# A change to a kernel

A Trainium2 kernel in raw Bass. Each change is traced through the code before it is run; then its result is given, and at the end why.

## The inputs

From the reference program:

~~~python
D_MODEL = 1024
BATCH = 1
SEQ = 512
DEPTH = 2
CHUNK = 64
Q_BLOCK = 128
D_MIX = D_MODEL
MLA_HEADS = 8
QK_NOPE = 64
QK_ROPE = 32
V_DIM = 64
Q_LORA = 256
KV_LORA = 128
ROPE_THETA = 10000.0
SGU_GROUPS = 4
SGU_GROUP_DIM = 64
SGU_WIDTH = SGU_GROUPS * SGU_GROUP_DIM
SGU_BLOCK = 128
LRU_HEADS = 4
LRU_HEAD_DIM = 64
LRU_WIDTH = LRU_HEADS * LRU_HEAD_DIM
CONV_W = 4
LRU_C = 8.0
D_IN = Q_LORA + KV_LORA + QK_ROPE + 2 * SGU_WIDTH + 2 * LRU_WIDTH
IN_SPLITS = (Q_LORA,
             Q_LORA + KV_LORA,
             Q_LORA + KV_LORA + QK_ROPE,
             Q_LORA + KV_LORA + QK_ROPE + SGU_WIDTH,
             Q_LORA + KV_LORA + QK_ROPE + 2 * SGU_WIDTH,
             Q_LORA + KV_LORA + QK_ROPE + 2 * SGU_WIDTH + LRU_WIDTH)
D_FF = 2816
N_EXPERTS = 8
TOP_K = 2
D_FF_EXPERT = 1408
N_DENSE = (DEPTH + 1) // 2
N_MOE = DEPTH // 2
NEG_INF = -1e30
kernel_name = "hybrid_mla_sgu_rglru_moe_trunk"
~~~

The reference program's inputs, by name, type and shape:

~~~text
x: float32 [1, 512, 1024]
c: float32 [1, 1024]
w_mod: float32 [2, 1024, 6144]
b_mod: float32 [2, 6144]
pre_mix_g: float32 [2, 1024]
post_mix_g: float32 [2, 1024]
w_in: float32 [2, 1024, 1440]
q_norm_g: float32 [2, 256]
w_uq: float32 [2, 256, 768]
kv_norm_g: float32 [2, 128]
w_ukv: float32 [2, 128, 1024]
sgu_ln_g: float32 [2, 256]
sgu_ln_b: float32 [2, 256]
sgu_w: float32 [2, 4, 128, 128]
sgu_b: float32 [2, 4, 128]
conv_w: float32 [2, 4, 256]
conv_b: float32 [2, 256]
lru_wa: float32 [2, 4, 64, 64]
lru_ba: float32 [2, 256]
lru_wx: float32 [2, 4, 64, 64]
lru_bx: float32 [2, 256]
lru_lambda: float32 [2, 256]
w_o: float32 [2, 1024, 1024]
pre_ffn_g: float32 [2, 1024]
post_ffn_g: float32 [2, 1024]
ffn_w_gate: float32 [1, 1024, 2816]
ffn_w_up: float32 [1, 1024, 2816]
ffn_w_down: float32 [1, 2816, 1024]
moe_router: float32 [1, 1024, 8]
moe_w_gate: float32 [1, 8, 1024, 1408]
moe_w_up: float32 [1, 8, 1024, 1408]
moe_w_down: float32 [1, 8, 1408, 1024]
~~~

## The kernel

This version passes the check below. Parts that the changes do not touch are left out, as marked.

~~~python
from contextlib import ExitStack
import numpy as np
import concourse.bass as bass
from concourse import mybir
F32 = mybir.dt.float32
F32R = mybir.dt.float32r
I32 = mybir.dt.int32
U32 = mybir.dt.uint32
ALU = mybir.AluOpType
ACT = mybir.ActivationFunctionType
AX = mybir.AxisListType
P = 128
L = 2
S = 512
T = S // P
D = 1024
KD = D // P
# ... lines 18 to 20 left out
QKR = QL + KVL + ROPE
SGU, LRU = 256, 256
NEG = -1e30
SCALE = (NOPE + ROPE) ** -0.5
FF, FFE, E = 2816, 1408, 8
NB = FFE // P
# ... lines 27 to 32 stand in the diff
SCORE_AT = ((5, 384), (6, 0), (5, 0), (4, 0))
SCORE_ORDER = (1, 0, 2, 3)
TURN_BANK = (3, 7)
EU = 4 * len(EW) + (NB + 1) // 2
def plan():
    units = []
    def mod(m):
        for kh in range(2):
# ... lines 41 to 45 left out
    for l in range(L):
        for part in range(3):
# ... lines 48 to 59 left out
        if l == 0:
            for g, blocks in enumerate(GROUPS):
# ... lines 62 to 66 left out
                step = 3 if len(blocks) == 6 else 4
# ... lines 68 to 76 left out
WEIGHTS = [r for r, u in enumerate(UNITS) if u[0] != "mod"]
MODS = [r for r, u in enumerate(UNITS) if u[0] == "mod"]
SB = len(WEIGHTS)
# ... lines 80 to 82 left out
def build(nc, a, out):
    with ExitStack() as ctx:
        base = 16512
        place = [base]
        def at(name, offset, shape, dt=F32):
            return nc.alloc_sbuf_tensor_at(name, shape, dt, offset=offset)
# ... lines 89 to 92 left out
        X_, RAW_, HT_, SPL_ = region(16384), region(32768), region(32768), region(49152)
        W_ = region(57856)
# ... lines 95 to 118 left out
        tmpm = at("tmpm", T1, [P, 2, D])
        act = at("act", W_, [P, 2, 6, S], F32R)
        yf = at("yf", W_ + 24576, [P, T, D])
        sgf = at("sgf", W_ + 40960, [P, 2, S])
        actf = at("actf", W_ + 45056, [P, 2, S])
# ... lines 124 to 139 stand in the diff
            small[0] += (n + 31) // 32 * 32
            return at(name, o, shape, dt)
        lg = little("lg", [P, T, E])
        mx8 = little("mx8", [P, T, 8])
# ... lines 144 to 160 stand in the diff
        gp = keep("gp", [P, 3, D])
        acc = keep("acc", [P, 2, 512])
        ident = keep("ident", [P, P])
        ones = keep("ones", [P, P])
        upper = keep("upper", [P, P])
# ... lines 166 to 190 left out
        sd = keep("sd", [P, 2, T])
        am = keep("am", [P, 2, 4, T])
        router = keep("router", [P, KD, E])
# ... lines 194 to 200 stand in the diff
        mraw_full = [sem(f"mraw_full{i}") for i in range(MRAWS)]
        mod_read, hi_ready, lo_ready, w_used, mod_ps, mod_out = map(sem, (
            "mod_read", "hi_ready", "lo_ready", "w_used", "mod_ps", "mod_out"))
        x_dma, c_dma, par_dma, lpar_dma, post_dma, zero_dma, out_dma = map(sem, (
            "x_dma", "c_dma", "par_dma", "lpar_dma", "post_dma", "zero_dma", "out_dma"))
        const_ready, cond_ready, sp_a, sp_b, sp_c, zeros_ready, zeros2_ready = map(sem, (
            "const_ready", "cond_ready", "sp_a", "sp_b", "sp_c", "zeros_ready", "zeros2_ready"))
        act_chain, dve_chain = sem("act_chain"), sem("dve_chain")
        rms_ready, xn_ready, xT_ps, hT_hi, hT_ready, x_upd, pss = map(sem, (
            "rms_ready", "xn_ready", "xT_ps", "hT_hi", "hT_ready", "x_upd", "pss"))
        za_ps, zb_ps, zc_ps, zq_cp, zuv_ready, zx_cp, zy_ready = map(sem, (
# ... lines 212 to 214 left out
        yT_hi, yT_ready = sem("yT_hi"), sem("yT_ready")
        xc_ready, gate_ps, gate_t, la_ready, ea_ready, lq_ready, lsq_ready, ylru = map(sem, (
            "xc_ready", "gate_ps", "gate_t", "la_ready", "ea_ready", "lq_ready", "lsq_ready", "ylru"))
        bd_ready, col_ps, col_ready, kr_ready, q_in, v2_ready = map(sem, (
            "bd_ready", "col_ps", "col_ready", "kr_ready", "q_in", "v2_ready"))
        qs_ready, zqn_ready, qkT_ps, att_in, v_ps, v_ready = map(sem, (
            "qs_ready", "zqn_ready", "qkT_ps", "att_in", "v_ps", "v_ready"))
        q_ps, k_ps, q_ev, k_ev, s_ps, nm_ready, exp_ready, pn_ready, pt_ps, pt_ev, o_ps = map(sem, (
            "q_ps", "k_ps", "q_ev", "k_ev", "s_ps", "nm_ready", "exp_ready", "pn_ready", "pt_ps", "pt_ev", "o_ps"))
        wo_ps, ye_free = sem("wo_ps"), sem("ye_free")
        gu_ps, silu_ready, act_mul, act_hi, act_ready, dn_ps, dn_ev = map(sem, (
# ... lines 226 to 235 stand in the diff
            if kind == "mod":
                return wmod[l, :, 4 * kh:4 * kh + 4, 512 * c:512 * c + 512], 4, 512
            if kind == "win":
                c0, w = ((QKR + 512, 512), (QKR, 512), (0, QKR))[c]
                return a["w_in"][l, 512 * kh:512 * kh + 512, c0:c0 + w].rearrange("(k p) n -> p k n", p=P), 4, w
# ... lines 241 to 245 left out
            n, f, step = l, c, kh
            return a["ffn_w_down"][0, P * f:P * (f + step), 512 * n:512 * n + 512].rearrange(
                "(k p) n -> p k n", p=P), step, 512
        def score(i):
            bank, c0 = SCORE_AT[i]
# ... lines 251 to 260 left out
        def _(eng):
            mods = weights = 0
            seen = []
            for r, u in enumerate(UNITS):
                if r >= RAWS:
                    kind, count = seen[r - RAWS]
# ... lines 267 to 276 left out
                if r == 0:
                    eng.dma_start(x[:], a["x"][0].rearrange("(t p) d -> p t d", p=P)).then_inc(x_dma, 16)
# ... lines 279 to 285 stand in the diff
                if j < 4 * len(EW):
                    c0, w = EW[j // 4]
                    name = "moe_w_gate" if j % 4 < 2 else "moe_w_up"
                    kh = j % 2
                    src = a[name][0][bass.ds(e, 1), 512 * kh:512 * kh + 512, c0:c0 + w].rearrange(
                        "a (k p) n -> p (a k) n", p=P)
                    dst = dst[:, 0:4 * w].rearrange("p (k n) -> p k n", k=4)
                else:
                    f = 2 * (j - 4 * len(EW))
                    k = min(2, NB - f)
                    src = a["moe_w_down"][0][bass.ds(e, 1), P * f:P * (f + k), :].rearrange(
                        "a (k p) n -> p (a k) n", p=P)
# ... lines 298 to 307 stand in the diff
                eng.wait_ge(x_upd, 3 * T + t + 1)
                eng.dma_start(out[0, P * t:P * t + P, :], x[:, t, :]).then_inc(out_dma, 16)
# ... lines 310 to 312 left out
        def _(eng):
            g = nc.gpsimd
            g.dma_start(cond[:, 0, :], a["c"][0].rearrange("(p k) -> p k", k=KD)).then_inc(c_dma, 16)
            g.dma_start(gp[:, 0, :], a["post_mix_g"][0:1, :].to_broadcast([P, D])).then_inc(post_dma, 16)
            g.dma_start(gp[:, 1, :], a["post_ffn_g"][0:1, :].to_broadcast([P, D])).then_inc(post_dma, 16)
            g.dma_start(gp[:, 2, :], a["post_ffn_g"][1:2, :].to_broadcast([P, D])).then_inc(post_dma, 16)
            g.memset(prow[:], 0.0).then_inc(zeros_ready, 1)
            eng.wait_ge(zeros_ready, 1)
            rows = [a["b_mod"].rearrange("l (k p) -> (l k) p", p=P)]
# ... lines 322 to 377 left out
            g.dma_start(gp[:, 0, :], a["post_mix_g"][1:2, :].to_broadcast([P, D])).then_inc(post_dma, 16)
            layer_params(1)
            sgu_mask(1)
            g.memset(gp[:, 1, :], 0.0).then_inc(zeros2_ready, 1)
# ... lines 382 to 388 stand in the diff
                for k in range(2):
# ... lines 390 to 413 stand in the diff
            def mm3(o, lhs, rhs, start, stop):
                (lh, ll), (rh, rl) = lhs, rhs
                mm(o, lh, rh, start=start, stop=False)
                mm(o, lh, rl, start=False, stop=False)
                return mm(o, ll, rh, start=False, stop=stop)
            def unit_of(s, k, w):
                v = spl[:, s % SPLS, :, 0:k * w].rearrange("p h (k n) -> p h k n", k=k)
                return lambda kk, c0, n: (v[:, 0, kk, c0:c0 + n], v[:, 1, kk, c0:c0 + n])
            def hi_lo(t, k, c0, n):
                return t[:, 0, k, c0:c0 + n], t[:, 1, k, c0:c0 + n]
            def tr(o, i):
                return nc.tensor.transpose(o, i, ident[:])
            def mod(m, bank):
# ... lines 427 to 431 left out
                if c // 2 in (2, 5):
                    mm(ps[:, bank, :], ones[:], v, start=True, stop=True, skip_group_check=True)
                    for q in range(4):
                        b = bmod[:, m // MODC, 4 * c + q:4 * c + q + 1].to_broadcast([P, P])
                        last = mm(ps[:, bank, P * q:P * q + P], b, ident[:], start=False, stop=True,
                                  skip_group_check=True)
# ... lines 438 to 614 left out
            def dense():
                s, m, downs = W_FF, 10, 0
                for g, blocks in enumerate(GROUPS):
# ... lines 618 to 644 left out
                    step = 3 if len(blocks) == 6 else 4
# ... lines 646 to 672 left out
                for t in range(T):
                    for n in range(2):
                        u = unit_of(s + n, step, 512)
                        if t == 0:
                            eng.wait_ge(lo_ready, s + n + 1)
# ... lines 678 to 682 left out
                        if t == 3:
                            last.then_inc(w_used, 1)
                        elif n == 1:
                            last.then_inc(dn_ps, 1)
# ... lines 687 to 754 stand in the diff
                last = tr(ps[0:P, 0, P * i:P * i + P], prow[:, i, :])
            last.then_inc(col_ps, 1)
# ... lines 757 to 773 left out
        def _(eng):
            A = nc.scalar.activation
            chain = [0]
            def link(ins):
                chain[0] += 1
                ins.then_inc(act_chain, 1)
                eng.wait_ge(act_chain, chain[0])
# ... lines 781 to 816 left out
            def mixer(l):
# ... lines 818 to 875 left out
                def turned(h, i):
                    n = HEADS * l + h
                    if h:
                        eng.wait_ge(o_ps, n)
                    eng.wait_ge(pt_ps, T * n + i + 1)
                    w = P * (i + 1)
                    A(pT[:, 0:i + 1, P * i:w], ps[:, TURN_BANK[i % 2], 0:w].rearrange("p (j q) -> p j q", j=i + 1),
                      ACT.Copy).then_inc(pt_ev, 1)
# ... lines 884 to 936 left out
                hi(s + 2)
            def experts():
# ... lines 939 to 990 stand in the diff
            eng.wait_ge(c_dma, 16)
            A(cond[:, 1, :], cond[:, 0, :], ACT.Silu).then_inc(cond_ready, 1)
            eng.wait_ge(const_ready, 1)
            eng.wait_ge(col_ps, 1)
            A(colp[:], ps[:, 0, 0:2 * P].rearrange("p (a b) -> p a b", a=2)[:, :, 0:96], ACT.Copy).then_inc(col_ready, 1)
            eng.wait_ge(col_ready, 1)
            link(A(sp[:, 0], lcol[:, 3], ACT.Abs))
            A(sp[:, 0], sp[:, 0], ACT.Exp, scale=-1.0).then_inc(sp_a, 1)
            eng.wait_ge(sp_b, 1)
            A(sp[:, 2], sp[:, 1], ACT.Ln).then_inc(sp_c, 1)
# ... lines 1001 to 1013 left out
        def _(eng):
            V = nc.vector
            chain = [0]
            def link(ins):
                chain[0] += 1
                ins.then_inc(dve_chain, 1)
                eng.wait_ge(dve_chain, chain[0])
            def after(ins, s, v):
                ins.then_inc(s, 1)
                eng.wait_ge(s, v)
# ... lines 1024 to 1029 left out
            def mod_half(m, kh):
# ... lines 1031 to 1035 left out
                for kk in range(4):
# ... lines 1037 to 1040 left out
                    else:
                        ins = V.scalar_tensor_tensor(out=v, in0=w, scalar=c, in1=v, op0=ALU.mult, op1=ALU.add)
# ... lines 1043 to 1049 left out
            def mod_evict(m, bank):
# ... lines 1051 to 1058 left out
                else:
                    k = slice(4 * half, 4 * half + 4)
                    dst = (modn if l else modc)[:, {0: 0, 1: 1, 3: 2, 4: 3}[kind], k]
                    ins = V.tensor_tensor(dst, ps[:, bank, 0:4], bmod[:, l, 4 * c:4 * c + 4], ALU.add)
                    if kind in (1, 4):
                        link(ins)
                        ins = V.scalar_tensor_tensor(out=dst, in0=dst, scalar=1.0, in1=gpre[:, kind // 4, l, k],
# ... lines 1066 to 1072 left out
            def post_tile(s, t, y, slot, tmp):
                eng.wait_ge(pss, T * s + t + 1)
                link(V.reciprocal(rinv[:, t:t + 1], rms[:, t:t + 1]))
                link(V.scalar_tensor_tensor(out=tmp[:, t % 2, :].rearrange("p (n c) -> p n c", n=2), in0=y,
                                            scalar=rinv[:, t:t + 1],
                                            in1=gp[:, slot, :].rearrange("p (n c) -> p n c", n=2),
                                            op0=ALU.mult, op1=ALU.mult))
                V.tensor_tensor(x[:, t, :], x[:, t, :], tmp[:, t % 2, :], ALU.add).then_inc(x_upd, 1)
# ... lines 1081 to 1095 left out
            def mixer(l):
# ... lines 1097 to 1113 left out
                for tap in range(3):
                    sh = 3 - tap
                    for j in range(2):
                        ins = V.scalar_tensor_tensor(out=lt[:, 0, j, sh:], in0=zxy[:, j, 0:S - sh],
# ... lines 1118 to 1156 left out
                for i, op in enumerate((ALU.mult, ALU.add)):
                    ins = V.tensor_tensor(v, v, lnrow[:, i:i + 1, :].to_broadcast([P, T, SGU]), op)
# ... lines 1159 to 1166 left out
                for g in range(4):
                    u = zuv[:, :, 64 * g:64 * g + 64]
                    o = ps[:, 5 + g // 2, 256 * (g % 2):256 * (g % 2) + 256].rearrange("p (t c) -> p t c", t=T)
                    ins = V.scalar_tensor_tensor(out=u, in0=o, scalar=sgub[:, l, g:g + 1], in1=u,
# ... lines 1171 to 1254 left out
            def dense():
# ... lines 1256 to 1300 left out
                for t in range(T + 2):
                    if t < T:
                        eng.wait_ge(*((dn_ps, 18 + t + 1) if t < 3 else (w_used, s + 2)))
                        o = yf[:, t, :].rearrange("p (n c) -> p n c", n=2)
                        V.tensor_tensor(o, ps[:, 2 * t:2 * t + 2, :], o, ALU.add).then_inc(dn_ev, 1)
                    if t == T - 1:
                        mod_evict(m - 1, 0)
                    if 1 <= t <= T:
                        eng.wait_ge(dn_ev, 24 + t)
                        post_tile(1, t - 1, yf[:, t - 1, :].rearrange("p (n c) -> p n c", n=2), 1, tmpf)
                    if t >= 2:
# ... lines 1312 to 1410 stand in the diff
            link(V.tensor_scalar(sp[:, 1], sp[:, 1], 1.0, None, ALU.subtract))
            link(V.tensor_scalar(sp[:, 3], sp[:, 1], 0.0, None, ALU.is_equal))
            link(V.tensor_tensor(sp[:, 1], sp[:, 1], sp[:, 3], ALU.add))
# ... lines 1414 to 1464 left out
~~~

## The check

Each version is built for the chip and then run in the instruction-level simulator with its race detector on. The run must end, and the outputs must be finite and agree with the reference within bounds. A version can fail by a data race, a semaphore race, a deadlock, NaN or inf, wrong values, a read of memory that it has not written, or a refusal by the build. The simulator fills memory that was never written with NaN and refuses most reads of bytes that still belong to an earlier tile. The race detector takes semaphore waits and drains, with what follows from them, as order. Queue order serves between TensorE's matmuls and transposes, except in the row-tile case below; on another engine it does not order a compute instruction's write after an earlier compute instruction's read, whatever the distance. It also counts as data races, when nothing orders them, two engines on one PSUM bank and 32-partition quadrant, reads included; two matmuls from different row tiles of one tiling mode into one bank and quadrant; and two Pool instructions in which different Q7 cores both read or both write the same 16 partitions, the cores being counted from each operand's start partition. A wait on an engine's compute instruction covers its earlier compute instructions. Most reads of SBUF or PSUM bytes last written under another tensor's name are refused, padding included.

## Change 1, to the kernel above

~~~diff
--- before.py
+++ after.py
@@ -27,6 +27,7 @@
 UNIT = 2048
 RAWS, SPLS, MRAWS = 4, 3, 6
 MAXT = 16
+MAXI, MAX2 = 12, 7
 MODC = 6 * D // 512
 GROUPS = [list(range(0, 6)), list(range(6, 12)), list(range(12, 18)), list(range(18, 22))]
 EW = [(0, 512), (512, 512), (1024, 384)]
@@ -124,16 +125,17 @@
         tmpf = at("tmpf", W_ + 49152, [P, 2, D])
         mraw = at("mraw", RAW_, [P, MRAWS, UNIT])
         hTf = at("hTf", HT_, [P, KD, S])
-        xgT = at("xgT", HT_ + 16384, [P, 2, KD, P], F32R)
+        xgT = [at(f"xgT{b}", HT_ + 16384 + 8192 * b, [P, 2, KD, P], F32R) for b in range(2)]
         yg = at("yg", HT_, [P, T, 2, D])
-        xg = at("xg", W_, [P, D])
-        acte = at("acte", W_ + 4096, [P, FFE])
-        sge = at("sge", W_ + 9728, [P, 512])
-        ye = at("ye", W_ + 11776, [P, D])
-        aT = at("aT", W_ + 35328, [P, 2, NB, P], F32R)
-        xfull = at("xfull", W_ + 46592, [P, KD, P])
+        lgt = at("lgt", W_ + 42496, [P, S])
+        xg = [at(f"xg{b}", W_ + 18944 * b, [P, D]) for b in range(2)]
+        acte = [at(f"acte{b}", W_ + 4096 + 2048 * b, [P, 512]) for b in range(2)]
+        sge = [at(f"sge{b}", W_ + 8192 + 2048 * b, [P, 512]) for b in range(2)]
+        ye = [at(f"ye{b}", W_ + 23040 + 4096 * b, [P, D]) for b in range(2)]
+        aT = [at(f"aT{b}", W_ + 31232 + 11264 * b, [P, 2, NB, P], F32R) for b in range(2)]
+        xfull = at("xfull", W_ + 53760, [P, KD, P])
         ym = at("ym", W_ + 18944, [P, T, D])
-        small = [W_ + 15872]
+        small = [W_ + 12288]
         def little(name, shape, dt=F32):
             n = int(np.prod(shape[1:])) * 4
             o = small[0]
@@ -144,17 +146,26 @@
         ix8 = little("ix8", [P, T, 8], U32)
         ixf = little("ixf", [P, T, 8])
         oh = little("oh", [P, 2, T, E])
-        msk = little("msk", [P, T, E])
+        msk = little("msk", [P, T + 1, E])
         gpos = little("gpos", [P, T, E])
         prod = little("prod", [P, 2, T, E])
         slf = little("slf", [P, 2, T])
         sli = little("sli", [P, 2, T], I32)
         gt = little("gt", [P, 2, T])
         ge = little("ge", [P, 2, T])
-        tl = little("tl", [P, 3, E])
-        cmp_ = little("cmp", [P, MAXT, E])
-        etf = little("etf", [P, 1 + MAXT])
-        eti = little("eti", [P, 1 + MAXT], I32)
+        cnt = little("cnt", [P, E])
+        above = little("above", [P, T, E])
+        pairs = little("pairs", [P, 2, E])
+        ends = little("ends", [P, 2, E])
+        starts = little("starts", [P, 2, E])
+        limit = little("limit", [P, E])
+        first = little("first", [P, E])
+        jump = little("jump", [P, E])
+        beyond = little("beyond", [P, T, E])
+        cmp_ = little("cmp", [P, 2, MAXT, E])
+        owner = little("owner", [P, 2, MAXT])
+        etf = little("etf", [P, 2 + MAXT])
+        eti = little("eti", [P, 2 + MAXT], I32)
         assert small[0] <= W_ + 18944
         def keep(name, shape, dt=F32):
             return at(name, region((int(np.prod(shape[1:])) * 4 + 31) // 32 * 32), shape, dt)
@@ -194,7 +205,8 @@
         iot = keep("iot", [P, MAXT])
         assert place[0] <= 229344, place[0]
         ps = ctx.enter_context(nc.psum_tensor("ps", [P, 8, 512], F32))
-        scratch = nc.dram_tensor("scratch", (MAXT * P, D), F32).ap()
+        tiles_dram = nc.dram_tensor("scratch", ((MAXI + MAX2 + 1) * P, D), F32).ap()
+        scratch = tiles_dram[0:MAXT * P, :]
         def sem(name):
             return ctx.enter_context(nc.semaphore(name))
         raw_full = [sem(f"raw_full{i}") for i in range(RAWS)]
@@ -226,10 +238,14 @@
             "gu_ps", "silu_ready", "act_mul", "act_hi", "act_ready", "dn_ps", "dn_ev"))
         lg_ps, msk_ready, pos_ps, gexp_in, gexp, tab_ready, scat_dma = map(sem, (
             "lg_ps", "msk_ready", "pos_ps", "gexp_in", "gexp", "tab_ready", "scat_dma"))
-        xg_dma, xg_ps, xg_full, xg_hi, xg_ready = map(sem, ("xg_dma", "xg_ps", "xg_full", "xg_hi", "xg_ready"))
-        e_ps, e_silu, e_mul, aT_ps, aT_hi, aT_ready, ye_ps, ye_ev, ye_dma, yg_dma, ym_ready = map(sem, (
-            "e_ps", "e_silu", "e_mul", "aT_ps", "aT_hi", "aT_ready", "ye_ps", "ye_ev", "ye_dma", "yg_dma",
-            "ym_ready"))
+        lgt_ps, lgt_ready, slots_ready = sem("lgt_ps"), sem("lgt_ready"), sem("slots_ready")
+        ym_ready = sem("ym_ready")
+        def of_tiles(name):
+            return [sem(name + "_a"), sem(name + "_b")]
+        xg_dma, xg_ps, xg_full, xg_hi, xg_ready = map(of_tiles, ("xg_dma", "xg_ps", "xg_full", "xg_hi", "xg_ready"))
+        e_silu, e_mul, aT_ps, aT_hi, aT_ready, ye_ev, ye_dma = map(of_tiles, (
+            "e_silu", "e_mul", "aT_ps", "aT_hi", "aT_ready", "ye_ev", "ye_dma"))
+        yg_dma = [sem(f"yg_dma{t}") for t in range(T)]
         wmod = a["w_mod"].rearrange("l (p k) n -> l p k n", k=KD)
         def src_of(u):
             kind, l, c, kh = u
@@ -279,7 +295,8 @@
             eng.wait_ge(lo_ready, SB)
             eng.wait_ge(lg_ps, 1)
             eng.wait_ge(tab_ready, 1)
-            n = eng.value_load(eti[0:1, 0:1], min_val=8, max_val=MAXT - 1)
+            eng.wait_ge(scat_dma, 16 * 2 * T)
+            n = eng.value_load(eti[0:1, 0:1], min_val=2, max_val=MAXI)
             def unit(i, e, j):
                 eng.wait_ge(lo_ready, i * EU + (SB + j - MRAWS + 1))
                 dst = mraw[:, j % MRAWS, :]
@@ -298,10 +315,10 @@
                     dst = dst[:, 0:k * D].rearrange("p (k n) -> p k n", k=k)
                 eng.dma_start(dst, src).then_inc(mraw_full[j % MRAWS], 16)
             with eng.Fori(0, n) as i:
-                e = eng.value_load(eti[0:1, bass.ds(i + 1, 1)], min_val=0, max_val=E - 1)
+                e = eng.value_load(eti[0:1, bass.ds(i + 2, 1)], min_val=0, max_val=E - 1)
                 for j in range(EU):
                     unit(i, e, j)
-            e = eng.value_load(eti[0:1, bass.ds(n + 1, 1)], min_val=0, max_val=E - 1)
+            e = eng.value_load(eti[0:1, bass.ds(n + 2, 1)], min_val=0, max_val=E - 1)
             for j in range(2):
                 unit(n, e, j)
             for t in range(T):
@@ -382,7 +399,7 @@
             eng.wait_ge(zeros2_ready, L + 1)
             for i in range(MAXT):
                 g.dma_start(scratch[P * i:P * i + P, :], gp[:, 1, :]).then_inc(zero_dma, 16)
-            eng.wait_ge(tab_ready, 1)
+            eng.wait_ge(slots_ready, 1)
             eng.wait_ge(xn_ready, 4 * T)
             eng.wait_ge(zero_dma, 16 * MAXT)
             for t in range(T):
@@ -390,24 +407,35 @@
                     g.indirect_dma_start(out=scratch, out_offset=bass.IndirectOffsetOnAxis(
                         ap=sli[:, k, t:t + 1], axis=0), in_=xn[:, t, :], in_offset=None).then_inc(scat_dma, 16)
             eng.wait_ge(scat_dma, 16 * 2 * T)
-            n = eng.value_load(eti[0:1, 0:1], min_val=8, max_val=MAXT - 1)
+            eng.wait_ge(tab_ready, 1)
+            n = eng.value_load(eti[0:1, 0:1], min_val=2, max_val=MAXI)
+            n2 = eng.value_load(eti[0:1, 1:2], min_val=1, max_val=MAX2)
             eng.sem_inc(ye_free, 1)
-            g.dma_start(xg[:], scratch[0:P, :]).then_inc(xg_dma, 16)
-            with eng.Fori(0, n) as i:
-                eng.wait_ge(xg_ps, i + 1)
-                g.dma_start(xg[:], scratch[bass.ds((i + 1) * P, P), :]).then_inc(xg_dma, 16)
-                eng.wait_ge(ye_ev, i + 1)
-                g.dma_start(scratch[bass.ds(i * P, P), :], ye[:]).then_inc(ye_dma, 16)
-                eng.wait_ge(xg_ready, i + 2)
+            for b in range(2):
+                g.dma_start(xg[b][:], scratch[P * b:P * b + P, :]).then_inc(xg_dma[b], 16)
+            def item(i, tiles, first_row):
+                for b in range(tiles):
+                    eng.wait_ge(xg_ps[b], i + 1)
+                    g.dma_start(xg[b][:], tiles_dram[bass.ds(first_row + P * (tiles + b), P), :]).then_inc(xg_dma[b], 16)
+                for b in range(tiles):
+                    eng.wait_ge(ye_ev[b], i + 1)
+                    g.dma_start(tiles_dram[bass.ds(first_row + P * b, P), :], ye[b][:]).then_inc(ye_dma[b], 16)
+                eng.wait_ge(xg_ready[0], i + 2)
+                if tiles == 2:
+                    eng.wait_ge(xg_ready[1], i + 2)
                 eng.wait_ge(lo_ready, i * EU + (SB + EU + 2))
-                eng.wait_ge(ye_dma, i * 16 + 16)
+                for b in range(tiles):
+                    eng.wait_ge(ye_dma[b], i * 16 + 16)
                 eng.sem_inc(ye_free, 1)
+            with eng.Fori(0, n2) as i:
+                item(i, 2, i * (2 * P))
+            with eng.Fori(n2, n) as i:
+                item(i, 1, (i + n2) * P)
             for t in range(T):
                 for k in range(2):
                     g.indirect_dma_start(out=yg[:, t, k, :], out_offset=None, in_=scratch,
                                          in_offset=bass.IndirectOffsetOnAxis(ap=sli[:, k, t:t + 1], axis=0)
-                                         ).then_inc(yg_dma, 16)
-                eng.wait_ge(yg_dma, 32 * (t + 1))
+                                         ).then_inc(yg_dma[t], 16)
         @block.tensor
         def _(eng):
             mm = nc.tensor.matmul
@@ -687,68 +715,83 @@
                 eng.wait_ge(dn_ev, 4 * downs + 1)
                 mod(m, 0)
             def route():
-                eng.wait_ge(par_dma, 16 * 14)
-                eng.wait_ge(hT_ready, KD * 4)
-                for t in range(T):
-                    for k in range(KD):
-                        last = mm(ps[:, 0, E * t:E * t + E], hTf[:, k, P * t:P * t + P], router[:, k, :],
-                                  start=(k == 0), stop=(k == KD - 1))
+                for k in range(KD):
+                    eng.wait_ge(hT_ready, KD * 3 + k + 1)
+                    last = mm(ps[0:E, 0, :], router[:, k, :], hTf[:, k, :], start=(k == 0), stop=(k == KD - 1))
+                last.then_inc(lgt_ps, 1)
+                eng.wait_ge(lgt_ready, 1)
+                for t in range(T):
+                    last = nc.tensor.transpose(ps[:, 1, E * t:E * t + E], lgt[0:E, P * t:P * t + P], ident[0:E, 0:E])
                 last.then_inc(lg_ps, 1)
                 eng.wait_ge(msk_ready, 1)
-                for t in range(T):
-                    for i in range(t + 1):
-                        mm(ps[:, 1, E * t:E * t + E], upper[:] if i == t else ones[:], msk[:, i, :],
-                           start=(i == 0), stop=(i == t))
-                for t in range(T):
-                    last = mm(ps[:, 2, 0:E], ones[:], msk[:, t, :], start=(t == 0), stop=(t == T - 1))
+                mm(ps[:, 2, 0:(T + 1) * E], upper[:], msk[:].rearrange("p t e -> p (t e)"), start=True, stop=True,
+                   skip_group_check=True)
+                for t in range(T):
+                    last = mm(ps[:, 2, E * (t + 1):E * (T + 1)].rearrange("p (t e) -> p t e", e=E), ones[:],
+                              msk[:, t:t + 1, :].to_broadcast([P, T - t, E]), start=False, stop=True,
+                              skip_group_check=True)
                 last.then_inc(pos_ps, 1)
-            def turn_rows(count):
-                eng.wait_ge(xg_dma, count * 16)
+            def turn_rows(b, count):
+                eng.wait_ge(xg_dma[b], count * 16)
                 for k in range(KD):
-                    last = tr(ps[:, 2 + k // 4, P * (k % 4):P * (k % 4) + P], xg[:, P * k:P * k + P])
-                last.then_inc(xg_ps, 1)
+                    last = tr(ps[:, 2 * b + k // 4, P * (k % 4):P * (k % 4) + P], xg[b][:, P * k:P * k + P])
+                last.then_inc(xg_ps[b], 1)
+            def item(i, tiles):
+                def unit(j, k, w):
+                    eng.wait_ge(lo_ready, i * EU + (SB + j + 1))
+                    return unit_of(SB + j, k, w)
+                def turn_act(c):
+                    bank = (4, 5, 0)[c]
+                    for b in range(tiles):
+                        eng.wait_ge(e_mul[b], i * 3 + (c + 1))
+                        for q in range(EW[c][1] // P):
+                            last = tr(ps[:, bank + 2 * b, P * q:P * q + P], acte[b][:, P * q:P * q + P])
+                        last.then_inc(aT_ps[b], 1)
+                for b in range(tiles):
+                    eng.wait_ge(xg_ready[b], i + 1)
+                for c, (c0, w) in enumerate(EW):
+                    for part in range(2):
+                        for kh in range(2):
+                            u = unit(4 * c + 2 * part + kh, 4, w)
+                            for b in range(tiles):
+                                if c and kh == 0:
+                                    eng.wait_ge((e_mul if part else e_silu)[b], i * 3 + c)
+                                for kk in range(4):
+                                    k = 4 * kh + kk
+                                    last = mm3(ps[:, 2 * b + part, 0:w], hi_lo(xgT[b], k, 0, P), u(kk, 0, w),
+                                               k == 0, k == KD - 1)
+                            last.then_inc(w_used, 1)
+                        if c and part == 0:
+                            if c == 1:
+                                eng.wait_ge(ye_free, i + 1)
+                            turn_act(c - 1)
+                for j in range(4 * len(EW), EU):
+                    f0 = 2 * (j - 4 * len(EW))
+                    step = min(2, NB - f0)
+                    u = unit(j, step, D)
+                    for b in range(tiles):
+                        eng.wait_ge(aT_ready[b], i * 3 + (3 if f0 >= 8 else 2))
+                        for q in range(step):
+                            for h in range(2):
+                                last = mm3(ps[:, 4 + 2 * b + h, :], hi_lo(aT[b], f0 + q, 0, P), u(q, 512 * h, 512),
+                                           f0 + q == 0, f0 + q == NB - 1)
+                    last.then_inc(w_used, 1)
+                    if f0 == 0:
+                        turn_act(2)
+                    if f0 == 2:
+                        for b in range(tiles):
+                            eng.wait_ge(aT_ready[b], i * 3 + 3)
+                            turn_rows(b, i + 2)
             def experts():
                 eng.wait_ge(tab_ready, 1)
-                n = eng.value_load(eti[0:1, 0:1], min_val=8, max_val=MAXT - 1)
-                turn_rows(1)
-                with eng.Fori(0, n) as i:
-                    def unit(j, k, w):
-                        eng.wait_ge(lo_ready, i * EU + (SB + j + 1))
-                        return unit_of(SB + j, k, w)
-                    def turn_act(c):
-                        eng.wait_ge(e_mul, i * 3 + (c + 1))
-                        if c == 2:
-                            eng.wait_ge(aT_ready, i * 3 + 1)
-                        for q in range(EW[c][1] // P):
-                            last = tr(ps[:, 6 + c % 2, P * q:P * q + P],
-                                      acte[:, EW[c][0] + P * q:EW[c][0] + P * q + P])
-                        last.then_inc(aT_ps, 1)
-                    eng.wait_ge(xg_ready, i + 1)
-                    for c, (c0, w) in enumerate(EW):
-                        if c == 2:
-                            eng.wait_ge(e_mul, i * 3 + 1)
-                        for part in range(2):
-                            for kh in range(2):
-                                u = unit(4 * c + 2 * part + kh, 4, w)
-                                for kk in range(4):
-                                    k = 4 * kh + kk
-                                    last = mm3(ps[:, 2 * (c % 2) + part, 0:w], hi_lo(xgT, k, 0, P), u(kk, 0, w),
-                                               k == 0, k == KD - 1)
-                                last.then_inc(w_used, 1)
-                        if c:
-                            turn_act(c - 1)
-                    turn_rows(i + 2)
-                    turn_act(2)
-                    for j in range(4 * len(EW), EU):
-                        f0 = 2 * (j - 4 * len(EW))
-                        step = min(2, NB - f0)
-                        u = unit(j, step, D)
-                        eng.wait_ge(aT_ready, i * 3 + (min(f0 + step - 1, NB - 1) // 4 + 1))
-                        for b in range(step):
-                            for h in range(2):
-                                last = mm3(ps[:, 4 + h, :], hi_lo(aT, f0 + b, 0, P), u(b, 512 * h, 512),
-                                           f0 + b == 0, f0 + b == NB - 1)
-                        last.then_inc(w_used, 1)
+                n = eng.value_load(eti[0:1, 0:1], min_val=2, max_val=MAXI)
+                n2 = eng.value_load(eti[0:1, 1:2], min_val=1, max_val=MAX2)
+                turn_rows(0, 1)
+                turn_rows(1, 1)
+                with eng.Fori(0, n2) as i:
+                    item(i, 2)
+                with eng.Fori(n2, n) as i:
+                    item(i, 1)
             eng.wait_ge(const_ready, 1)
             eng.wait_ge(par_dma, 16 * 14)
             for i in range(2):
@@ -939,52 +982,54 @@
                 eng.wait_ge(gexp_in, 1)
                 A(ge[:, 0, :], ge[:, 0, :], ACT.Exp).then_inc(gexp, 1)
                 eng.wait_ge(tab_ready, 1)
-                n = eng.value_load(eti[0:1, 0:1], min_val=8, max_val=MAXT - 1)
+                n = eng.value_load(eti[0:1, 0:1], min_val=2, max_val=MAXI)
+                n2 = eng.value_load(eti[0:1, 1:2], min_val=1, max_val=MAX2)
                 def part(i, j):
                     eng.wait_ge(mraw_full[j % MRAWS], i * (16 * EU // MRAWS) + 16 * (j // MRAWS + 1))
                     eng.wait_ge(w_used, i * EU + (SB + j - SPLS + 1))
                     w = unit_size(j % EU)
                     A(spl[:, (SB + j) % SPLS, 0, 0:w], mraw[:, j % MRAWS, 0:w], ACT.Copy).then_inc(hi_ready, 1)
-                def rows(count):
-                    eng.wait_ge(xg_full, count)
-                    A(xgT[:, 0], xfull[:], ACT.Copy).then_inc(xg_hi, 1)
-                part(0, 0)
-                part(0, 1)
-                rows(1)
-                with eng.Fori(0, n) as i:
+                def rows(b, count):
+                    eng.wait_ge(xg_full[b], count)
+                    A(xgT[b][:, 0], xfull[:], ACT.Copy).then_inc(xg_hi[b], 1)
+                def item(i, tiles):
                     def silu(c):
                         eng.wait_ge(w_used, i * EU + (SB + 4 * c + 2))
                         w = EW[c][1]
-                        eng.wait_ge(e_mul, i * 3 + c) if c else None
-                        A(sge[:, 0:w], ps[:, 2 * (c % 2), 0:w], ACT.Silu).then_inc(e_silu, 1)
+                        for b in range(tiles):
+                            if c:
+                                eng.wait_ge(e_mul[b], i * 3 + c)
+                            A(sge[b][:, 0:w], ps[:, 2 * b, 0:w], ACT.Silu).then_inc(e_silu[b], 1)
                     def turned(c):
-                        eng.wait_ge(aT_ps, i * 3 + (c + 1))
                         w = EW[c][1]
-                        A(aT[:, 0, 4 * c:4 * c + w // P, :].rearrange("p f q -> p (f q)"), ps[:, 6 + c % 2, 0:w],
-                          ACT.Copy).then_inc(aT_hi, 1)
-                    for j in range(2, 6):
+                        for b in range(tiles):
+                            eng.wait_ge(aT_ps[b], i * 3 + (c + 1))
+                            A(aT[b][:, 0, 4 * c:4 * c + w // P, :].rearrange("p f q -> p (f q)"),
+                              ps[:, (4, 5, 0)[c] + 2 * b, 0:w], ACT.Copy).then_inc(aT_hi[b], 1)
+                    for j in range(2, EU + 2):
                         part(i, j)
-                        if j == 4:
-                            silu(0)
-                    for j in range(6, 10):
-                        part(i, j)
-                        if j == 8:
-                            silu(1)
-                    turned_at = {11: 0}
-                    for j in range(10, 14):
-                        part(i, j)
-                        if j in turned_at:
-                            turned(0)
-                        if j == 12:
-                            silu(2)
-                    turned(1)
-                    rows(i + 2)
-                    turned(2)
-                    for j in range(14, 20):
-                        part(i, j)
+                        if j in (4, 8, 12):
+                            silu(j // 4 - 1)
+                        if j in (8, 12):
+                            turned(j // 4 - 2)
+                        if j == 15:
+                            turned(2)
+                        if j == 16:
+                            for b in range(tiles):
+                                rows(b, i + 2)
                     eng.wait_ge(w_used, i * EU + (SB + EU))
                     eng.wait_ge(ye_free, i + 1)
-                    A(ye[:].rearrange("p (h c) -> p h c", h=2), ps[:, 4:6, :], ACT.Copy).then_inc(ye_ev, 1)
+                    for b in range(tiles):
+                        A(ye[b][:].rearrange("p (h c) -> p h c", h=2), ps[:, 4 + 2 * b:6 + 2 * b, :],
+                          ACT.Copy).then_inc(ye_ev[b], 1)
+                part(0, 0)
+                part(0, 1)
+                rows(0, 1)
+                rows(1, 1)
+                with eng.Fori(0, n2) as i:
+                    item(i, 2)
+                with eng.Fori(n2, n) as i:
+                    item(i, 1)
                 for t in range(T):
                     eng.wait_ge(ym_ready, t + 1)
                     post_stat(3, t, ym[:, t, :], yg[:, t, 0, :])
@@ -1312,99 +1357,138 @@
                         pre_tile(2, t - 2)
                 lo(s + 3)
             def route():
+                V.memset(msk[:, T, :], 0.0)
+                eng.wait_ge(lgt_ps, 1)
+                V.tensor_copy(lgt[0:E, :], ps[0:E, 0, :]).then_inc(lgt_ready, 1)
                 eng.wait_ge(lg_ps, 1)
-                link(V.tensor_copy(lg[:], ps[:, 0, 0:T * E].rearrange("p (t e) -> p t e", t=T)))
-                for t in range(T):
-                    link(V.max(mx8[:, t, :], lg[:, t, :]))
-                    link(V.max_index(ix8[:, t, :], mx8[:, t, :], lg[:, t, :]))
+                link(V.tensor_copy(lg[:], ps[:, 1, 0:T * E].rearrange("p (t e) -> p t e", t=T)))
+                for t in range(T):
+                    ins = V.max(mx8[:, t, :], lg[:, t, :])
+                link(ins)
+                for t in range(T):
+                    ins = V.max_index(ix8[:, t, :], mx8[:, t, :], lg[:, t, :])
+                link(ins)
                 link(V.tensor_copy(ixf[:], ix8[:]))
                 ex = iot[:, 0:E].unsqueeze(1).to_broadcast([P, T, E])
                 for k in range(2):
-                    link(V.tensor_tensor(oh[:, k], ex, ixf[:, :, k:k + 1].to_broadcast([P, T, E]), ALU.is_equal))
-                after(V.tensor_tensor(msk[:], oh[:, 0], oh[:, 1], ALU.add), msk_ready, 1)
+                    ins = V.tensor_tensor(oh[:, k], ex, ixf[:, :, k:k + 1].to_broadcast([P, T, E]), ALU.is_equal)
+                link(ins)
+                V.tensor_tensor(msk[:, 0:T], oh[:, 0], oh[:, 1], ALU.add).then_inc(msk_ready, 1)
                 V.tensor_tensor(ge[:, 0, :], mx8[:, :, 1], mx8[:, :, 0], ALU.subtract).then_inc(gexp_in, 1)
                 eng.wait_ge(gexp, 1)
                 link(V.tensor_scalar(ge[:, 1, :], ge[:, 0, :], 1.0, None, ALU.add))
                 link(V.reciprocal(gt[:, 0, :], ge[:, 1, :]))
                 link(V.tensor_tensor(gt[:, 1, :], gt[:, 0, :], ge[:, 0, :], ALU.mult))
                 eng.wait_ge(pos_ps, 1)
-                link(V.tensor_copy(tl[:, 1, :], ps[:, 2, 0:E]))
-                link(V.tensor_scalar(tl[:, 0, :], tl[:, 1, :], 0.0, None, ALU.is_gt))
-                for r in range(1, T):
-                    link(V.scalar_tensor_tensor(out=tl[:, 0, :], in0=tl[:, 1, :], scalar=float(P * r), in1=tl[:, 0, :],
-                                                op0=ALU.is_gt, op1=ALU.add))
-                link(V.tensor_tensor_scan(tl[:, 1, :], ones[:, 0:E], tl[:, 0, :], 0.0, ALU.mult, ALU.add))
-                link(V.tensor_tensor(tl[:, 2, :], tl[:, 1, :], tl[:, 0, :], ALU.subtract))
-                link(V.scalar_tensor_tensor(out=gpos[:], in0=tl[:, 2:3, :].to_broadcast([P, T, E]), scalar=float(P),
-                                            in1=ps[:, 1, 0:T * E].rearrange("p (t e) -> p t e", t=T),
-                                            op0=ALU.mult, op1=ALU.add))
+                rank = ps[:, 2, 0:T * E].rearrange("p (t e) -> p t e", t=T)
+                link(V.tensor_copy(cnt[:], ps[:, 2, T * E:(T + 1) * E]))
+                for r in range(T):
+                    ins = V.tensor_scalar(above[:, r, :], cnt[:], float(P * r), None, ALU.is_gt)
+                link(ins)
+                V.tensor_tensor(pairs[:, 1], above[:, 0], above[:, 2], ALU.add)
+                link(V.tensor_tensor(pairs[:, 0], above[:, 1], above[:, 3], ALU.add))
+                link(V.tensor_tensor(pairs[:, 1], pairs[:, 1], pairs[:, 0], ALU.subtract))
+                for r in range(2):
+                    ins = V.tensor_tensor_scan(ends[:, r], ones[:, 0:E], pairs[:, r], 0.0, ALU.mult, ALU.add)
+                link(ins)
+                V.tensor_tensor(starts[:], ends[:], pairs[:], ALU.subtract)
+                V.tensor_scalar(limit[:], pairs[:, 0], 2.0 * P, None, ALU.mult)
+                link(V.tensor_scalar(etf[:, 1:2], ends[:, 0, E - 1:E], 1.0, None, ALU.max))
+                V.scalar_tensor_tensor(out=etf[:, 0:1], in0=ends[:, 1, E - 1:E], scalar=1.0, in1=etf[:, 1:2],
+                                       op0=ALU.max, op1=ALU.add)
+                V.tensor_scalar(first[:], starts[:, 0], 2.0 * P, None, ALU.mult)
+                link(V.tensor_scalar(jump[:], ends[:, 0], etf[:, 1:2], -2.0 * P, ALU.subtract, ALU.mult))
+                V.scalar_tensor_tensor(out=jump[:], in0=starts[:, 1], scalar=float(P), in1=jump[:],
+                                       op0=ALU.mult, op1=ALU.add)
+                link(V.tensor_tensor(beyond[:], rank, limit[:].unsqueeze(1).to_broadcast([P, T, E]), ALU.is_ge))
+                V.tensor_tensor(gpos[:], rank, first[:].unsqueeze(1).to_broadcast([P, T, E]), ALU.add)
+                link(V.tensor_tensor(beyond[:], beyond[:], jump[:].unsqueeze(1).to_broadcast([P, T, E]), ALU.mult))
+                link(V.tensor_tensor(gpos[:], gpos[:], beyond[:], ALU.add))
                 for k in range(2):
-                    link(V.tensor_tensor(prod[:, k], oh[:, k], gpos[:], ALU.mult))
-                    link(V.reduce_sum(slf[:, k, :], prod[:, k], AX.X))
-                link(V.tensor_copy(sli[:], slf[:]))
-                link(V.tensor_tensor(cmp_[:], tl[:, 1:2, :].to_broadcast([P, MAXT, E]),
-                                     iot[:].unsqueeze(2).to_broadcast([P, MAXT, E]), ALU.is_le))
-                link(V.reduce_sum(etf[:, 1:], cmp_[:], AX.X))
-                link(V.tensor_scalar(etf[:, 1:], etf[:, 1:], float(E - 1), None, ALU.min))
-                link(V.tensor_copy(etf[:, 0:1], tl[:, 1, E - 1:E]))
+                    ins = V.tensor_tensor(prod[:, k], oh[:, k], gpos[:], ALU.mult)
+                link(ins)
+                for k in range(2):
+                    ins = V.reduce_sum(slf[:, k, :], prod[:, k], AX.X)
+                link(ins)
+                V.tensor_copy(sli[:], slf[:]).then_inc(slots_ready, 1)
+                link(V.tensor_scalar(ends[:, 1], ends[:, 1], etf[:, 1:2], None, ALU.add))
+                for r in range(2):
+                    ins = V.tensor_tensor(cmp_[:, r], ends[:, r:r + 1, :].to_broadcast([P, MAXT, E]),
+                                          iot[:].unsqueeze(2).to_broadcast([P, MAXT, E]), ALU.is_le)
+                link(ins)
+                for r in range(2):
+                    ins = V.reduce_sum(owner[:, r], cmp_[:, r], AX.X)
+                link(ins)
+                link(V.tensor_tensor(owner[:, 0], owner[:, 0], owner[:, 1], ALU.subtract))
+                V.tensor_scalar(etf[:, 2:], iot[:], etf[:, 1:2], None, ALU.is_lt)
+                link(V.tensor_tensor(etf[:, 2:], etf[:, 2:], owner[:, 0], ALU.mult))
+                link(V.tensor_tensor(etf[:, 2:], etf[:, 2:], owner[:, 1], ALU.add))
+                link(V.tensor_scalar(etf[:, 2:], etf[:, 2:], float(E - 1), None, ALU.min))
                 V.tensor_copy(eti[:], etf[:]).then_inc(tab_ready, 1)
             def experts():
                 eng.wait_ge(tab_ready, 1)
-                n = eng.value_load(eti[0:1, 0:1], min_val=8, max_val=MAXT - 1)
+                n = eng.value_load(eti[0:1, 0:1], min_val=2, max_val=MAXI)
+                n2 = eng.value_load(eti[0:1, 1:2], min_val=1, max_val=MAX2)
                 def part(i, j):
                     eng.wait_ge(hi_ready, i * EU + (SB + j + 1))
                     w = unit_size(j % EU)
                     o = spl[:, (SB + j) % SPLS]
                     V.tensor_tensor(o[:, 1, 0:w], mraw[:, j % MRAWS, 0:w], o[:, 0, 0:w].bitcast(F32),
                                     ALU.subtract).then_inc(lo_ready, 1)
-                def rows(count):
-                    eng.wait_ge(xg_ps, count)
+                def rows(b, count):
+                    eng.wait_ge(xg_ps[b], count)
                     for k in range(KD):
-                        ins = V.tensor_scalar(xfull[:, k, :], ps[:, 2 + k // 4, P * (k % 4):P * (k % 4) + P],
+                        ins = V.tensor_scalar(xfull[:, k, :], ps[:, 2 * b + k // 4, P * (k % 4):P * (k % 4) + P],
                                               modn[:, 3, k:k + 1], modn[:, 2, k:k + 1], ALU.mult, ALU.add)
-                    ins.then_inc(xg_full, 1)
-                    eng.wait_ge(xg_hi, count)
-                    V.tensor_tensor(xgT[:, 1], xfull[:], xgT[:, 0].bitcast(F32), ALU.subtract).then_inc(xg_ready, 1)
+                    ins.then_inc(xg_full[b], 1)
+                    eng.wait_ge(xg_hi[b], count)
+                    V.tensor_tensor(xgT[b][:, 1], xfull[:], xgT[b][:, 0].bitcast(F32), ALU.subtract).then_inc(
+                        xg_ready[b], 1)
+                def item(i, tiles):
+                    def multiply(c):
+                        eng.wait_ge(w_used, i * EU + (SB + 4 * c + 4))
+                        w = EW[c][1]
+                        for b in range(tiles):
+                            eng.wait_ge(e_silu[b], i * 3 + (c + 1))
+                            if c:
+                                eng.wait_ge(aT_ps[b], i * 3 + c)
+                            V.tensor_tensor(acte[b][:, 0:w], sge[b][:, 0:w], ps[:, 2 * b + 1, 0:w],
+                                            ALU.mult).then_inc(e_mul[b], 1)
+                    def turned(c):
+                        w = EW[c][1]
+                        f = slice(4 * c, 4 * c + w // P)
+                        for b in range(tiles):
+                            eng.wait_ge(aT_hi[b], i * 3 + (c + 1))
+                            V.tensor_tensor(aT[b][:, 1, f, :],
+                                            ps[:, (4, 5, 0)[c] + 2 * b, 0:w].rearrange("p (f q) -> p f q", q=P),
+                                            aT[b][:, 0, f, :].bitcast(F32), ALU.subtract).then_inc(aT_ready[b], 1)
+                    for j in range(2, EU + 2):
+                        if j in (6, 10, 14):
+                            multiply((j - 6) // 4)
+                        part(i, j)
+                        if j in (8, 12):
+                            turned(j // 4 - 2)
+                        if j == 15:
+                            turned(2)
+                        if j == 16:
+                            for b in range(tiles):
+                                rows(b, i + 2)
                 part(0, 0)
                 part(0, 1)
-                rows(1)
-                with eng.Fori(0, n) as i:
-                    def multiply(c):
-                        eng.wait_ge(e_silu, i * 3 + (c + 1))
-                        eng.wait_ge(w_used, i * EU + (SB + 4 * c + 4))
-                        c0, w = EW[c]
-                        V.tensor_tensor(acte[:, c0:c0 + w], sge[:, 0:w], ps[:, 2 * (c % 2) + 1, 0:w],
-                                        ALU.mult).then_inc(e_mul, 1)
-                    def turned(c):
-                        eng.wait_ge(aT_hi, i * 3 + (c + 1))
-                        w = EW[c][1]
-                        f = slice(4 * c, 4 * c + w // P)
-                        V.tensor_tensor(aT[:, 1, f, :], ps[:, 6 + c % 2, 0:w].rearrange("p (f q) -> p f q", q=P),
-                                        aT[:, 0, f, :].bitcast(F32), ALU.subtract).then_inc(aT_ready, 1)
-                    for j in range(2, 6):
-                        part(i, j)
-                    multiply(0)
-                    for j in range(6, 10):
-                        part(i, j)
-                    multiply(1)
-                    part(i, 10)
-                    part(i, 11)
-                    turned(0)
-                    part(i, 12)
-                    part(i, 13)
-                    multiply(2)
-                    turned(1)
-                    rows(i + 2)
-                    turned(2)
-                    for j in range(14, 20):
-                        part(i, j)
-                for t in range(T):
-                    eng.wait_ge(yg_dma, 32 * (t + 1))
+                rows(0, 1)
+                rows(1, 1)
+                with eng.Fori(0, n2) as i:
+                    item(i, 2)
+                with eng.Fori(n2, n) as i:
+                    item(i, 1)
+                for t in range(T):
+                    eng.wait_ge(yg_dma[t], 32)
                     link(V.tensor_scalar(ym[:, t, :], yg[:, t, 0, :], gt[:, 0, t:t + 1], None, ALU.mult))
                     V.scalar_tensor_tensor(out=ym[:, t, :], in0=yg[:, t, 1, :], scalar=gt[:, 1, t:t + 1],
                                            in1=ym[:, t, :], op0=ALU.mult, op1=ALU.add).then_inc(ym_ready, 1)
-                for t in range(T):
-                    post_tile(3, t, ym[:, t, :].rearrange("p (n c) -> p n c", n=2), 2, tmpf)
+                    if t:
+                        post_tile(3, t - 1, ym[:, t - 1, :].rearrange("p (n c) -> p n c", n=2), 2, tmpf)
+                post_tile(3, T - 1, ym[:, T - 1, :].rearrange("p (n c) -> p n c", n=2), 2, tmpf)
             eng.wait_ge(sp_a, 1)
             after(V.tensor_scalar(sp[:, 1], sp[:, 0], 1.0, None, ALU.add), sp_b, 1)
             eng.wait_ge(sp_c, 1)
~~~

### Trace

1. The diff, hunk by hunk.
 - Constants: MAXI=12 and MAX2=7 are added.
 - SBUF in W_/HT_: `xgT`, `xg`, `acte`, `sge`, `ye` and `aT` are doubled, `xfull` stays single, and `lgt` is new. `small` starts at W_+12288. `msk` gains a row, and new small tables replace `tl`.
 - DRAM: 20 tiles of 128 rows, with `scratch` the first 16.
 - Semaphores: per-tile pairs, `lgt_ps`, `lgt_ready`, `slots_ready`, and `yg_dma[t]`.
 - Sync engine: bounds on n, expert index at i+2, and an added `scat_dma` wait.
 - Pool: an `item` of two tiles or one, in loops 0..n2 and n2..n.
 - TensorE: routing through transposed logits, one rank/count group in bank 2, and an `item` using banks 0-3 and 4-7.
 - ScalarE: the same split.
 - VectorE: new routing arithmetic, fewer `link` calls, and `item`/`rows(b, ...)`.

2. Space. W_ is 57856 bytes. `xg[0]` is 0-4096, `acte` 4096-8192, `sge` 8192-12288, small from 12288, `xg[1]` 18944-23040, `ye` 23040-31232, `aT` 31232-53760, `xfull` 53760-57856. The small tables sum as 512+256+160+128+256 = 1312 through `prod`. The four slot and gate tables add 128 and `cnt` 32, giving 1472. `above` 128, `pairs`/`ends`/`starts` 192, `limit`/`first`/`jump` 96 and `beyond` 128 give 2016. `cmp_` 1024, `owner` 128, `etf` and `eti` 96 each give 3360. The end is 15648, below 18944. `xgT[1]` ends at HT_+32768. Space closes.

3. Routing on TensorE. `ps[0:E, 0, :]` gets [8,512] from `router[:, k, :]` [128,8] and `hTf[:, k, :]`, one bank. The transpose takes [8,128] with an 8x8 identity to [128,8]. In bank 2 the first matmul writes columns 0:40 with start=True. For t=0 the next adds to columns 8:40 (4 groups), for t=3 to 32:40 (1 group). All bits are set, so it accumulates; group 4 is the total because `msk[:, T, :]` is zero. The memset precedes the instruction carrying `msk_ready`, and a wait on that one covers it. Whether `hT_ready` counts per k, and which bank each k reads, lies in left-out lines.

4. Slot arithmetic. `pairs[:,0]` = above1+above3 is floor(m/2), and `pairs[:,1]` is the odd tile. A rank past `limit` gets rank + 256·starts0 + 256·(n2−ends0) + 128·starts1, which is the row in tile 2·n2+starts1. That matches `item(i, 1, (i + n2) * P)`, first trip i=n2, tile 2·n2. The values are right.

5. DRAM reads past the zeroed part? The last prefetch is tile n+n2 = 2·n2+n1. Real tiles number at most 15; with no singles there are at most 7 pairs, giving 14+1=15. Tile 15 is inside the 16 zeroed tiles, so this closes.

6. Order inside VectorE's `route`. Each dropped `link` asks whether the next instruction reads the result.
 - `V.max`, `max_index`, `oh` and `above`: independent slices, `link(ins)` on the last. Closed.
 - `pairs[:, 1]` unlinked, then `link(... pairs[:, 0] ...)`, then the subtract. Closed by that link.
 - `starts`, `limit`, `link(etf[:, 1:2])`, then the readers. Closed.
 - `first` is followed by `link(jump)` before `gpos` reads it. The in-place update of `jump` is followed by `link(beyond)` before the multiply. Closed.
 - The expert row: `link(owner[:, 0] ...)`, then `V.tensor_scalar(etf[:, 2:], iot[:], etf[:, 1:2], None, ALU.is_lt)` with no increment and no wait. The very next instruction is `link(V.tensor_tensor(etf[:, 2:], etf[:, 2:], owner[:, 0], ALU.mult))`. It reads the 16 words just written and overwrites them. The link after it orders only what follows.

7. Does VectorE's own pipeline order that pair? The Trainium skill's VectorE page says the DRAIN does not make a same-engine read-after-write safe, with stale reads measured between consecutive ops, and asks for a semaphore. No wait, drain or intervening instruction stands between the two. This is an unordered write and read of `etf[:, 2:18]` on every run.

8. Banks in `item`. Gate in bank 2b, up in 2b+1. The c=1 gate waits on `e_silu[b]` at 3i+1, its up part on `e_mul[b]` at 3i+1. `turn_act(2)` uses banks 0 and 2 after `e_mul[b]` 3i+3, which covers ScalarE's read of the gate and VectorE's of the up part. `turn_rows` waits on `aT_ready[b]` 3i+3. Bank 4 is reused after `ye_free` i+1. ScalarE reads before VectorE through `aT_hi`. Bank order closes.

9. Hang? EU=18. ScalarE at j=8 needs w_used SB+6, which comes before `turn_act(0)`. `multiply(0)` sits before VectorE's part 6 and needs only SB+4. At j=15 ScalarE needs SB+13, which is unit 12 and needs `aT_ready` 3i+2, given at VectorE's j=12. At j=16, SB+14 is unit 13, before its wait on `aT_ready` 3i+3, given at VectorE's j=15. In the single-tile phase only the `[0]` semaphores are waited on, and those counts continue with i. No cycle appears.

10. The single `xfull`, used for b=0 and then b=1. `rows(0, 1)` ends with `V.tensor_tensor(xgT[b][:, 1], xfull[:], ...).then_inc(xg_ready[b], 1)`, which reads `xfull`. `rows(1, 1)` waits on `xg_ps[1]` at 1, then writes `xfull` with `tensor_scalar`. Does `xg_ps[1]` follow `xg_ready[0]`? TensorE runs `turn_rows(0, 1)` and `turn_rows(1, 1)` back to back, the second waiting only on `xg_dma[1]`. ScalarE's read is covered by VectorE's wait on `xg_hi[0]`; VectorE's own subtract is not. The stated check does not let queue order place this write after the earlier read, at any distance. It recurs at j=16 of every two-tile item, where `turn_rows(1, i+2)` waits on `aT_ready[1]`, also issued before the subtract. A second data race.

11. Tail. `ym` at W_+18944 overlaps `xg[1]`, `ye` and `aT[0]`. Pool waits on `ye_dma` and `xg_ready` before the gathers, and VectorE on `yg_dma[t]` at 32. `tmpf` over `xfull` and `aT[1]` is ordered by the same chain. Closed.

12. Weighing. The index arithmetic, space, banks and counts hold on the printed lines. Two missing orders on VectorE remain: the read of `etf[:, 2:]` directly after its unlinked write, met first during routing, and the overwrite of `xfull` between the two tiles. Neither depends on the data, since both run at least once. The forecast is a data race, reported first at `etf`.

Verdict before the run: it fails with a data race (chance of passing: 4 in 100).

### Result

The version failed with a data race.

~~~text
RaceCondition: Single-core race (core 0)
READ(etf_119) without proper synchronization with prior op WRITE(etf_119) which is DVE instruction #926, but this READ is only synchronized with DVE instructions through #925.
Prior Instruction I-8683 : DVE TensorScalarPtr wait:S[dve_chain]>=337 out=[dt.float32@etf_119_set+2:[[18, 128], [1, 16]]] in=[dt.float32@iot_147_set:[[16, 128], [1, 16]], dt.float32@etf_119_set+1:[[18, 128], [1, 1]]] op0=AluOpType.is_lt reverse0=False op1=AluOpType.bypass reverse1=False apply_transpose=False is_tensor_scalar_addr=False is_scalar_tensor_tensor=False is_tensor_tensor_scan=False negate_second_output=False 
Current Instruction I-8684 : DVE TensorTensor out=[dt.float32@etf_119_set+2:[[18, 128], [1, 16]]] in=[dt.float32@etf_119_set+2:[[18, 128], [1, 16]], dt.float32@owner_118_set:[[32, 128], [1, 16]]] op=AluOpType.mult  update:S[dve_chain]++1
~~~

## Trying a fix

Steps 6 and 7 found it: I-8683, DVE #926, writes `etf` words 2 to 17 without an increment, and I-8684 reads them, synchronized only through #925. A link on the `is_lt` supplies the order. Step 10 has the same slip on `xfull`, mended by a wait on `xg_ready[b]`.

~~~diff
--- before.py
+++ after.py
@@ -1421,5 +1421,5 @@
                 link(ins)
                 link(V.tensor_tensor(owner[:, 0], owner[:, 0], owner[:, 1], ALU.subtract))
-                V.tensor_scalar(etf[:, 2:], iot[:], etf[:, 1:2], None, ALU.is_lt)
+                link(V.tensor_scalar(etf[:, 2:], iot[:], etf[:, 1:2], None, ALU.is_lt))
                 link(V.tensor_tensor(etf[:, 2:], etf[:, 2:], owner[:, 0], ALU.mult))
                 link(V.tensor_tensor(etf[:, 2:], etf[:, 2:], owner[:, 1], ALU.add))
@@ -1445,4 +1445,5 @@
                     V.tensor_tensor(xgT[b][:, 1], xfull[:], xgT[b][:, 0].bitcast(F32), ALU.subtract).then_inc(
                         xg_ready[b], 1)
+                    eng.wait_ge(xg_ready[b], count)
                 def item(i, tiles):
                     def multiply(c):
~~~

The added link makes the multiply wait for the comparison, and `link` counts itself, so no total moves. The subtract is the `count`-th increment of `xg_ready[b]`, so VectorE waits only for its own issued work and cannot hang there; the next write of `xfull` then follows the read. Remaining risk lies in routing on left-out lines: whether `hT_ready` counts per `k`, and which bank each `k` reads while bank 0 is written. The other printed hazards appear ordered. Chance of passing: 80 in 100.

The patched version passed the check.

The pass shows both patched places accepted together and, in the simulator, the left-out `hT_ready` counts and banks adequate; it was not run on a chip. The link cures the reported fault. The `xfull` wait, never tested alone, is needed only after tile 0 of a pair. After tile 1 or a single tile it adds more order than needed, because TensorE's later `lo_ready` waits already cover the subtract.

## Why change 1 failed

The rule is in the stated check: waits and drains give order, and DVE queue order does not cover this read. The `link` around the multiply puts its wait after it, too late for its own operands. Before change 1 the `etf[:, 1:]` steps were each inside `link`.

A chip can be harmed too. The Trainium skill's VectorE page reports stale reads on trn2 between two consecutive DVE ops with no semaphore, including the writer's last ≈32 bf16 columns. These exact instructions were not run on a chip. Those measurements are of reads after writes. The `xfull` fault is a write after a read on one engine, so it rests on the check's rule, and no run here shows that a chip would go wrong there.

The trace in hindsight. The forecast before the first run was right. Step 6 decided it by finding the comparison "with no increment and no wait", and step 7 applied the VectorE warning. Step 3 left `hT_ready` per k to left-out lines.

Step 10's second fault, the overwrite of `xfull` between tiles, follows from the printed lines and the check's rule. The patched version waits on `xg_ready[b]` after each subtract and so does not have it. A version with only the link was not run, so no run showed this fault by itself. The failure itself leaves steps 8, 9 and 11 open; the pass of the patched version supports them in the simulator.

To carry over. When a change drops per-instruction waits from a chain of VectorE ops, check each read against the last unwaited write of the same bytes. When tiles are doubled but one staging buffer stays single, check that waits or drains order its rewrite after the last read, directly or through another engine.
